# A change to a kernel

A Trainium2 kernel in raw Bass. Each change is traced through the code before it is run; then its result is given, and at the end why.

## The inputs

From the reference program:

~~~python
D_MODEL = 1024
BATCH = 1
SEQ = 1024
DEPTH = 2
N_EVEN = (DEPTH + 1) // 2
N_ODD = DEPTH // 2
NORM_EPS = 1e-5
GLA_HEADS = 4
GLA_DK = 64
GLA_DV = 128
GLA_KEY = GLA_HEADS * GLA_DK
GLA_VAL = GLA_HEADS * GLA_DV
GLA_GATE_RANK = 16
GLA_GATE_NORMALIZER = 16.0
GLA_CHUNK = 64
RWKV_HEADS = 8
RWKV_HEAD = 64
RWKV_W = RWKV_HEADS * RWKV_HEAD
RWKV_DECAY_RANK = 64
RWKV_A_RANK = 64
RWKV_LN_EPS = 64e-5
RWKV_SHIFT = 3 * RWKV_W + RWKV_DECAY_RANK + RWKV_A_RANK
MIX0 = GLA_VAL + RWKV_W
SPLIT0 = [GLA_KEY, 2 * GLA_KEY, 2 * GLA_KEY + GLA_VAL,
          2 * GLA_KEY + GLA_VAL + GLA_GATE_RANK,
          2 * GLA_KEY + GLA_VAL + GLA_GATE_RANK + RWKV_SHIFT]
IN0 = 2 * GLA_KEY + GLA_VAL + GLA_GATE_RANK + RWKV_SHIFT + MIX0
SPLIT_RWKV = [RWKV_W, 2 * RWKV_W, 3 * RWKV_W, 3 * RWKV_W + RWKV_DECAY_RANK]
SWA_Q_HEADS = 16
SWA_KV_HEADS = 4
SWA_GROUP = SWA_Q_HEADS // SWA_KV_HEADS
SWA_HEAD = 64
WINDOW = 128
ROPE_DIMS = SWA_HEAD // 4
ROPE_THETA = 500000.0
def setup_inputs(seed: int = 0) -> dict:
    key = jax.random.key(seed)
    ks = jax.random.split(key, 24)
    f32 = jnp.float32
    nrm = lambda k, s: jax.random.normal(k, s, f32)
    return {
        "x": nrm(ks[0], (BATCH, SEQ, D_MODEL)),
        "norm_w": 1.0 + 0.02 * nrm(ks[1], (DEPTH, D_MODEL)),
        "w_in0": nrm(ks[2], (N_EVEN, D_MODEL, IN0)) * D_MODEL ** -0.5,
        "gla_gk_up": nrm(ks[3], (N_EVEN, GLA_GATE_RANK, GLA_KEY)) * GLA_GATE_RANK ** -0.5,
        "gla_gk_bias": 0.1 * nrm(ks[4], (N_EVEN, GLA_KEY)),
        "gla_norm_w": 1.0 + 0.02 * nrm(ks[5], (N_EVEN, GLA_DV)),
        "rwkv_mu": jax.random.uniform(ks[6], (N_EVEN, RWKV_SHIFT), f32),
        "rwkv_w0": jax.random.uniform(ks[7], (N_EVEN, RWKV_W), f32, -4.0, 1.0),
        "rwkv_w_up": nrm(ks[8], (N_EVEN, RWKV_DECAY_RANK, RWKV_W)) * 0.5 * RWKV_DECAY_RANK ** -0.5,
        "rwkv_a0": 0.2 * nrm(ks[9], (N_EVEN, RWKV_W)),
        "rwkv_a_up": nrm(ks[10], (N_EVEN, RWKV_A_RANK, RWKV_W)) * 0.5 * RWKV_A_RANK ** -0.5,
        "rwkv_k_k": 0.85 + 0.05 * nrm(ks[11], (N_EVEN, RWKV_W)),
        "rwkv_k_a": 1.0 + 0.05 * nrm(ks[12], (N_EVEN, RWKV_W)),
        "rwkv_r_k": 0.1 * nrm(ks[13], (N_EVEN, RWKV_HEADS, RWKV_HEAD)),
        "rwkv_ln_w": 1.0 + 0.02 * nrm(ks[14], (N_EVEN, RWKV_W)),
        "rwkv_ln_b": 0.02 * nrm(ks[15], (N_EVEN, RWKV_W)),
        "w_out0": nrm(ks[16], (N_EVEN, MIX0, D_MODEL)) * MIX0 ** -0.5,
        "w_in1": nrm(ks[17], (N_ODD, D_MODEL, IN1)) * D_MODEL ** -0.5,
        "b_in1": 0.02 * nrm(ks[18], (N_ODD, SWA_QKV)),
        "attn_sinks": 0.5 * nrm(ks[19], (N_ODD, SWA_Q_HEADS)),
        "w_out1": nrm(ks[20], (N_ODD, MIX1, D_MODEL)) * MIX1 ** -0.5,
        "b_out1": 0.02 * nrm(ks[21], (N_ODD, D_MODEL)),
        "final_norm_w": 1.0 + 0.02 * nrm(ks[22], (D_MODEL,)),
    }
def setup_inputs(seed=0):
    import zlib
    import numpy as np
    out = dict(_drawn_inputs(seed))
    spreads = {}
    factors = {'gla_gk_bias': 3.512,
     'gla_norm_w': 101.02,
     'rwkv_w_up': 3.812,
     'rwkv_k_k': 71.96,
     'rwkv_k_a': 2.891,
     'rwkv_ln_w': 128.466,
     'rwkv_ln_b': 118.995,
     'b_in1': 106.64,
     'attn_sinks': 200.0,
     'b_out1': 47.891,
     'final_norm_w': 22.606,
     'rwkv_r_k': 8.0,
     'w_in1': 4.582,
     'w_out1': 4.341}
    for name, (base, spread) in spreads.items():
        noise = np.random.default_rng([zlib.crc32(name.encode()), seed]).standard_normal(out[name].shape)
        drawn = base * np.exp(spread * noise) if base else spread * noise
        out[name] = __import__('jax').numpy.asarray(drawn.astype(out[name].dtype))
    for name, factor in factors.items():
        out[name] = (out[name] * factor).astype(out[name].dtype)
    return out
~~~

## The kernel

This version passes the check below. Parts that the changes do not touch are left out, as marked.

~~~python
from contextlib import ExitStack
import concourse.bass as bass
from concourse import mybir
F = mybir.dt.float32
I32 = mybir.dt.int32
ALU = mybir.AluOpType
ACT = mybir.ActivationFunctionType
AX = mybir.AxisListType
ds = bass.ds
P = 128
T = 1024
D = 1024
KT = D // P
TT = T // P
C = 64
NC = T // C
HB = 512
PAIRS = 4
GP = 2
LEVELS = 6
EPS = 1e-5
# ... lines 22 to 25 left out
Q_TILES = 8
NEG = -1.0e30
# ... lines 28 to 34 left out
NPAR = _at
# ... lines 36 to 42 left out
def trunk(nc, x, w0t, wup, gkup, wout0, w1t, wv1, bv1, wout1, par, bout1, fnorm, ident_d, istack_d, bdones_d,
          maska_d, scan_d, maskd_d, maskb_d, cos_d, sin_d, band_d, out):
    root = ExitStack()
    with root:
        def sb(name, shape, dt=F, ctx=root):
            return ctx.enter_context(nc.sbuf_tensor(name, shape, dt))
        def sem(name):
            return root.enter_context(nc.semaphore(name))
        PS = [root.enter_context(nc.psum_tensor(f"ps{i}", [P, HB], F)) for i in range(8)]
        par_sb = sb("par", [P, NPAR])
        ident = sb("ident", [P, P])
        istack = sb("istack", [P, C])
        small = sb("small", [P, 64])
        def col(name, i=0, n=1):
            return par_sb[:, _COLS[name] + i:_COLS[name] + i + n]
        const_in = sem("const_in")
        const2_in = sem("const2_in")
        row_in = [sem(f"row_in{t}") for t in range(TT)]
        turns = [0]
        norms, norm_sems = [0], {}
# ... lines 63 to 70 stand in the diff
                norm_sems.update((n, sem("norm_" + n)) for n in
                                 "squared rooted inverted scaled turned kept_act kept_dve eps_set".split())
            squared, rooted, inverted, scaled, turned, kept_act, kept_dve, eps_set = norm_sems.values()
            r, g0 = TT * again, 2 * TT * again
            ms, sd, rs, eps = small[:, 0:8], small[:, 8:16], small[:, 16:24], small[:, 24:25]
# ... lines 76 to 82 stand in the diff
                        extra_load(sp)
# ... lines 84 to 92 stand in the diff
                        act.wait_ge(squared, r + t + 1)
                        act.activation(sd[:, t:t + 1], ms[:, t:t + 1], ACT.Sqrt, bias=eps, scale=1.0 / D).then_inc(rooted, 1)
                    act.wait_ge(const_in, 16 * 3)
                    for g in range(1, 16, 2):
                        half, k = divmod(g, KT)
                        act.wait_ge(turned, g0 + g + 1)
                        act.activation(dst[:, k, half * HB:(half + 1) * HB], PS[g % 4][:], ACT.Copy,
                                       scale=col(norm_name, k)).then_inc(kept_act, 1)
# ... lines 101 to 107 stand in the diff
                        dve.tensor_scalar(normed[:, t, :], rows[:, t, :], rs[:, t:t + 1], None, ALU.mult).then_inc(scaled, 1)
                        if t == 3:
                            dve.wait_ge(const_in, 16 * 3)
                    for g in range(0, 16, 2):
                        half, k = divmod(g, KT)
                        dve.wait_ge(turned, g0 + g + 1)
                        dve.tensor_scalar(dst[:, k, half * HB:(half + 1) * HB], PS[g % 4][:], col(norm_name, k), None,
                                          ALU.mult).then_inc(kept_dve, 1)
                @block.tensor
                def _(pe):
# ... lines 118 to 124 stand in the diff
                        for j in range(4):
# ... lines 126 to 225 stand in the diff
    nrm, cum, e2, e1a = (GV[:, i, :] for i in range(4))
    nka, mid = small[:, 32:36], small[:, 40:56]
    tile_bank = [PS[0:2], PS[2:4]]
    tile_done = sem("tile_done")
    tile_kept = sem("tile_kept")
    mixed = sem("mixed")
    xw_tanh = sem("xw_tanh")
    low_done = sem("low_done")
# ... lines 234 to 242 left out
    chain = sem("p0_chain")
# ... lines 244 to 252 left out
    with nc.Block() as block:
        @block.sync
        def _(sp):
            with sp.Fori(1, W0_TILES // 2) as i:
                for n in range(2):
                    sp.wait_ge(tile_done, 2 * i + (n - 1))
                    sp.sem_inc(step, 1)
                    sp.dma_start(WB[:, n], w0t[ds(2 * i + n, 1)].rearrange("o p k c -> (o p) k c")).then_inc(w_in[n], 16)
        @block.tensor
        def _(pe):
            def tile(n, par, turn=None):
                pe.wait_ge(w_in[par], 16 * (n // 2 if turn is None else turn) + 16)
                if not isinstance(n, int) or n >= 2:
                    pe.wait_ge(tile_kept, n - 1)
                for h in range(2):
                    for k in range(KT):
                        last = pe.matmul(tile_bank[par][h][:], WB[:, par, k, :], HN[:, k, h * HB:(h + 1) * HB],
                                         start=(k == 0), stop=(k == KT - 1))
                last.then_inc(tile_done, 1)
            tile(0, 0)
            tile(1, 1)
            pe.wait_ge(const_in, 16 * 4)
# ... lines 275 to 375 left out
            def link(ins):
                count[0] += 1
                ins.then_inc(chain, 1)
                dve.wait_ge(chain, count[0])
# ... lines 380 to 440 left out
def chunks0(nc, sb, sem, ctx, PS, AR, BK, VT, QK, GV, G, GG, small, ident, istack, maska_d, maskd_d, maskb_d):
    def buf(name, shape, dt=F):
        return sb(name, shape, dt, ctx=ctx)
# ... lines 444 to 462 left out
    GQS, GKS = (buf(n, [P, GP, 2, C]) for n in ("GQS", "GKS"))
    GVS = buf("GVS", [P, GP, 2, C])
    GA = buf("GA", [P, GP, 2, C])
    GVT, GS, GO = (buf(n, [P, GP, P]) for n in ("GVT", "GS", "GO"))
# ... lines 467 to 474 left out
    def after(eng, name, n, plain=False):
# ... lines 476 to 481 left out
    with nc.Block() as block:
        @block.sync
        def _(sp):
            sp.dma_start(maska[:], maska_d).then_inc(s["masks_in"], 16)
            sp.dma_start(maskd[:], maskd_d).then_inc(s["masks_in"], 16)
            sp.dma_start(maskb[:], maskb_d).then_inc(s["masks_in"], 16)
# ... lines 488 to 614 left out
        def _(dve):
# ... lines 616 to 632 left out
            def normalise(n):
# ... lines 634 to 640 left out
                for h, rows in halves():
                    ins = dve.tensor_tensor(OB[rows, :, h, :], OC[rows], lsd[rows].unsqueeze(2).to_broadcast([C, PAIRS, C]),
                                            ALU.mult)
                ins.then_inc(s["ob_kept"], 1)
            def body(c, apply=True):
                b = PS[0][:].rearrange("p (q a t) -> p q a t", q=PAIRS, a=2)
                def mask_to(dst, src, kind, done):
                    for h, rows in halves():
                        ins = dve.tensor_tensor(dst[rows, kind, :, h, :], src[rows, :, kind],
# ... lines 650 to 721 left out
        def _(act):
# ... lines 723 to 742 left out
            def body(c, apply=True, last=False):
                if apply:
                    keep_u(c)
                for l in range(1, LEVELS):
# ... lines 747 to 764 left out
                    if l == 4:
# ... lines 766 to 774 left out
                        act.activation(grs, gss, ACT.Sqrt, scale=1.0 / P, bias=geps).then_inc(s["g_rooted"], 1)
                after(act, "g_ot", c + 1)
                keep(GV[:, :, ds(c * C, C)], PS[7][:, 0:GP * P].rearrange("p (q t) -> p q t", t=C), "g_out_kept")
            act.wait_ge(s["joints_set"], 1)
            act.wait_ge(s["staged_zero"], 1)
            stage_a(0)
            body(0, apply=False)
            with act.Fori(1, NC - 1) as c:
                body(c)
            body(NC - 1, last=True)
            keep_u(NC)
            root(NC)
# ... lines 787 to 910 stand in the diff
    chain = sem("p1_chain")
    step = sem("p1_step")
    bqs = small[:, 32:40]
    swap = [8 + i for i in range(8)] + list(range(8)) + list(range(16, 32))
# ... lines 915 to 922 stand in the diff
                    sp.sem_inc(step, 1)
                    sp.dma_start(W1[:, n], w1t[ds(2 * i + n, 1)].rearrange("o p k c -> (o p) k c")).then_inc(w_in[n], 16)
        @block.tensor
        def _(pe):
            pe.wait_ge(rope_in, 64)
            for t in range(TT):
                if t >= 2:
                    pe.wait_ge(v_kept, t - 1)
                for k in range(KT):
                    last = pe.matmul(PS[4 + t % 2][:, 0:256], HN[:, k, t * P:(t + 1) * P], WV[:, k, :],
                                     start=(k == 0), stop=(k == KT - 1))
                last.then_inc(v_done, 1)
            def tile(n, par, turn):
                pe.wait_ge(w_in[par], 16 * turn + 16)
                if not isinstance(n, int):
                    pe.wait_ge(tile_kept, n - 1)
                for h in range(2):
                    for k in range(KT):
                        last = pe.matmul(PS[2 * par + h][:], W1[:, par, k, :], HN[:, k, h * HB:(h + 1) * HB],
                                         start=(k == 0), stop=(k == KT - 1))
                last.then_inc(tile_done, 1)
# ... lines 944 to 949 left out
        def _(act):
            def keep(n, dst, func, **kw):
                act.wait_ge(tile_done, n + 1)
                for h in range(2):
                    ins = act.activation(dst[:, h * HB:(h + 1) * HB], PS[2 * (n % 2) + h][:], func, **kw)
                ins.then_inc(tile_kept, 1)
            act.wait_ge(bq, 1)
            for j in range(Q_TILES):
                keep(W1_Q + j, QT[:, j, :], ACT.Identity, scale=GLA_SCALE, bias=bqs[:, j:j + 1])
            for j in range(2):
                keep(W1_K + j, KTT[:, j, P:], ACT.Identity, bias=col("b_k", j))
            for j in range(KT):
                keep(W1_GATE + j, SG1[:, j, :], ACT.Silu)
        @block.vector
        def _(dve):
            count = [0]
            def link(ins):
                count[0] += 1
                ins.then_inc(chain, 1)
                dve.wait_ge(chain, count[0])
            dve.tensor_scalar(bqs, col("b_q", 0, 8), GLA_SCALE, None, ALU.mult).then_inc(bq, 1)
            dve.memset(KTT[:, :, 0:P], 0.0)
            dve.memset(V1[:, 0, :], 0.0)
            dve.wait_ge(rope_in, 64)
            for t in range(TT):
                dve.wait_ge(v_done, t + 1)
                dve.tensor_tensor(V1[:, t + 1, :], PS[4 + t % 2][:, 0:256], BV[:], ALU.add).then_inc(v_kept, 1)
            for j in range(Q_TILES + 2):
                x = QT[:, j, :] if j < Q_TILES else KTT[:, j - Q_TILES, P:]
                dve.wait_ge(tile_kept, j + 1)
                link(dve.stream_shuffle(SW[:], x, swap))
# ... lines 981 to 1000 stand in the diff
    STEPS = Q_TILES * NB
    with nc.Block() as block:
        def after(eng, name, n, plain=False):
            if not isinstance(n, int) or n > 0:
                eng.wait_ge(s[name], n)
                if plain:
                    eng.sem_inc(s["step"], 1)
        def there(i, count):
            return not isinstance(i, int) or 0 <= i < count
        def over_blocks(eng, body, drain=True):
            for n in range(2):
                body(n, n, 0, range(Q_TILES))
            with eng.Fori(1, NB // 2) as i:
                for n in range(2):
                    body(2 * i + n, n, i, range(Q_TILES))
            if drain:
# ... lines 1017 to 1028 stand in the diff
                after(pe, "scored", g - 1)
                for a in range(2):
                    rows = slice(a * C, (a + 1) * C)
                    last = pe.matmul(PS[2 * (j % 2) + a][:, 0:2 * P], QS[rows, u, j, :], KS2[rows, u, j // 4, :],
                                     start=True, stop=True)
                last.then_inc(s["s_prod"], 1)
            def turn_probs(t, j):
                after(pe, "exped", t + 1)
                after(pe, "pt_kept", t - 1)
                for a in range(2):
                    for b in range(2):
                        last = pe.transpose(PS[4 + j % 2][:, (2 * a + b) * P:(2 * a + b + 1) * P],
                                            PR[:, j % 2, a, b * P:(b + 1) * P], ident[:])
                last.then_inc(s["turned"], 1)
            def values(t, j, n, half):
# ... lines 1044 to 1046 left out
                for a in range(2):
                    kv = 2 * (j // 4) + a
                    for b in range(2):
                        last = pe.matmul(PS[6 + j // HT][:, (j % HT) * P + a * C:(j % HT) * P + (a + 1) * C],
# ... lines 1051 to 1053 left out
                last.then_inc(s["pv_done"], 1)
            def turn_output(half, b):
                after(pe, "o_kept", half + 1)
                for j in range(HT):
                    last = pe.transpose(PS[6 + b][:, j * P:(j + 1) * P], OS[:, HT * b + j, :], ident[:])
                last.then_inc(s["o_turned"], 1)
# ... lines 1060 to 1075 left out
        def _(act):
            def body(n, u, turn, steps):
                for j in steps:
                    g = Q_TILES * n + j
                    if not there(g, STEPS):
                        continue
                    after(act, "scored", g + 1)
                    after(act, "turned", g - 1)
                    for a in range(2):
                        h = 2 * j + a
                        ins = act.activation(PR[:, j % 2, a, :], SC[:, j % 2, a, :], ACT.Exp, scale=-1.0, bias=nm[:, h:h + 1],
                                             accum_out=rs[:, h:h + 1])
                    ins.then_inc(s["exped"], 1)
                    if j % HT == HT - 1:
                        half, hs = 2 * n + j // HT, slice(2 * (j + 1 - HT), 2 * (j + 1))
                        after(act, "es_in", half + 1)
                        act.activation(es[:, hs], es[:, hs], ACT.Exp).then_inc(s["es_exp"], 1)
            over_blocks(act, body)
        @block.vector
        def _(dve):
            def heads(b):
                return slice(2 * HT * b, 2 * HT * (b + 1))
            def mask_and_max(g, j, first):
# ... lines 1099 to 1105 left out
                ins.then_inc(s["scored"], 1)
            def sink_logits(half, b):
                after(dve, "scored", HT * (half + 1))
                dve.tensor_tensor(es[:, heads(b)], nm[:, heads(b)], nsink[:, heads(b)], ALU.subtract
                                  ).then_inc(s["es_in"], 1)
            def keep_probs(t, j):
                after(dve, "turned", t + 1)
                after(dve, "pv_done", t - 1)
                dve.tensor_copy(PT[:, j % 2].rearrange("p a k -> p (a k)"), PS[4 + j % 2][:]).then_inc(s["pt_kept"], 1)
            def denominators(half, b):
                after(dve, "es_exp", half + 1)
                dve.tensor_tensor(es[:, heads(b)], es[:, heads(b)], rs[:, heads(b)], ALU.add).then_inc(s["es_added"], 1)
                dve.wait_ge(s["es_added"], half + 1)
                dve.reciprocal(es[:, heads(b)], es[:, heads(b)]).then_inc(s["es_ready"], 1)
            def divide(half, b):
                after(dve, "es_ready", half + 1)
                after(dve, "pv_done", HT * (half + 1))
                dve.tensor_tensor(OS[:, HT * b:HT * (b + 1), :].rearrange("p j (a v) -> p (j a) v", a=2),
                                  PS[6 + b][:].rearrange("p (h v) -> p h v", v=C),
                                  es[:, heads(b)].unsqueeze(2).to_broadcast([P, 2 * HT, C]), ALU.mult
                                  ).then_inc(s["o_kept"], 1)
            def gate(half, b, n):
                after(dve, "o_turned", half + 1)
                sg = SG1[:, HT * b:HT * (b + 1), ds(n * P, P)]
                dve.tensor_tensor(sg, sg, PS[6 + b][:].rearrange("p (j q) -> p j q", j=HT), ALU.mult
                                  ).then_inc(s["gated"], 1)
            def body(n, u, turn, steps):
                for j in steps:
                    g, half = Q_TILES * n + j, 2 * n + j // HT
# ... lines 1135 to 1137 left out
                            sink_logits(half, j // HT)
                    if there(g - 2, STEPS):
                        keep_probs(g - 2, (j - 2) % Q_TILES)
                    if j % HT == 1 and there(half - 1, 2 * NB):
                        denominators(half - 1, 1 - j // HT)
                    if j % HT == HT - 1 and there(half - 1, 2 * NB):
                        divide(half - 1, 1 - j // HT)
                    if j % HT == 1 and there(half - 2, 2 * NB):
# ... lines 1146 to 1152 stand in the diff
    f = {k: np.ascontiguousarray(v) for k, v in inputs.items()}
    def tiles(w, cols):
        out = np.zeros((len(cols), P, KT, P), np.float32)
        for i, c in enumerate(cols):
            out[i, :, :, :len(c)] = w[:, c].reshape(KT, P, len(c)).transpose(1, 0, 2)
        return out
    def run(a, n=P):
        return list(range(a, a + n))
# ... lines 1161 to 1165 left out
    w0t = tiles(f["w_in0"][0], cols)
# ... lines 1167 to 1173 left out
    w1t = tiles(w1, [order[i * P:(i + 1) * P] for i in range(8)] + [run(kq + i * P) for i in range(2)]
                + [[gq1 + o for o in order[i * P:(i + 1) * P]] for i in range(8)])
    wv1 = np.ascontiguousarray(w1[:, vq:vq + 256].reshape(KT, P, 256).transpose(1, 0, 2))
    wout0 = np.ascontiguousarray(f["w_out0"][0].reshape(KT, P, D).transpose(1, 0, 2))
    wout1 = np.ascontiguousarray(f["w_out1"][0][order].reshape(KT, P, D).transpose(1, 0, 2))
    wup = np.zeros((P, 2, PAIRS * P), np.float32)
    wup[:C, 0], wup[C:, 1] = f["rwkv_w_up"][0], f["rwkv_a_up"][0]
    wup = wup.reshape(P, 2 * PAIRS * P)
    b_in = f["b_in1"][0]
# ... lines 1183 to 1189 left out
    par = np.zeros((P, NPAR), np.float32)
# ... lines 1191 to 1196 left out
    ident = np.eye(P, dtype=np.float32)
    istack = (t[:, None] == np.arange(C)).astype(np.float32)
    bdones = (h[:, None] == h[None, :]).astype(np.float32)
    cc = np.arange(C)
    maska = np.stack([t[:, None] < cc, t[:, None] <= cc], 1).astype(np.float32)
    scanm = np.broadcast_to((np.arange(T) % C != 0).astype(np.float32), (P, T)).copy()
# ... lines 1203 to 1222 left out
    band = np.stack([np.where(inside & (j >= P), 0.0, NEG), np.where(inside, 0.0, NEG)], 1).astype(np.float32)
# ... lines 1224 to 1243 left out
~~~

## The check

Each version is built for the chip and then run in the instruction-level simulator with its race detector on. The run must end, and the outputs must be finite and agree with the reference within bounds. A version can fail by a data race, a semaphore race, a deadlock, NaN or inf, wrong values, a read of memory that it has not written, or a refusal by the build. The simulator fills memory that was never written with NaN and refuses most reads of bytes that still belong to an earlier tile.

## Change 1, to the kernel above

~~~diff
--- before.py
+++ after.py
@@ -63,8 +63,8 @@
         def row_turn():
             turns[0] += 1
             return turns[0]
-        def norm_transpose(rows, normed, scratch, dst, norm_name, load=None, extra_load=None, next_loads=None):
-            turn = row_turn()
+        def norm_transpose(rows, normed, scratch, dst, norm_name, load=None, extra_load=None):
+            turn = row_turn() if load is not None else 0
             again = norms[0]
             norms[0] += 1
             if not again:
@@ -76,7 +76,7 @@
             with nc.Block() as block:
                 @block.sync
                 def _(sp):
-                    if load is not None:
+                    if rows is not None:
                         for t in range(TT):
                             sp.dma_start(rows[:, t, :], load[:, t, :]).then_inc(row_in[t], 16)
                     if extra_load:
@@ -84,9 +84,8 @@
                 @block.scalar
                 def _(act):
                     act.wait_ge(eps_set, again + 1)
-                    for t in range(TT):
-                        if load is not None:
-                            act.wait_ge(row_in[t], 16 * turn)
+                    for t in range(TT if rows is not None else 0):
+                        act.wait_ge(row_in[t], 16 * turn)
                         if t:
                             act.wait_ge(squared, r + t)
                         act.activation(scratch, rows[:, t, :], ACT.Square, accum_out=ms[:, t:t + 1]).then_inc(squared, 1)
@@ -101,7 +100,7 @@
                 @block.vector
                 def _(dve):
                     dve.memset(eps, EPS).then_inc(eps_set, 1)
-                    for t in range(TT):
+                    for t in range(TT if rows is not None else 0):
                         dve.wait_ge(rooted, r + t + 1)
                         dve.reciprocal(rs[:, t:t + 1], sd[:, t:t + 1]).then_inc(inverted, 1)
                         dve.wait_ge(inverted, r + t + 1)
@@ -118,7 +117,7 @@
                     pe.wait_ge(const_in, 16 * 3)
                     for g in range(16):
                         half, k = divmod(g, KT)
-                        if g % KT == 0:
+                        if g % KT == 0 and rows is not None:
                             pe.wait_ge(scaled, r + 4 * half + 4)
                         if g >= 4:
                             pe.wait_ge(kept_act if g % 2 else kept_dve, r + (g - 4) // 2 + 1)
@@ -126,100 +125,81 @@
                             last = pe.transpose(PS[g % 4][:, j * P:(j + 1) * P],
                                                 normed[:, 4 * half + j, k * P:(k + 1) * P], ident[:])
                         last.then_inc(turned, 1)
-        layer0 = ExitStack()
-        with layer0:
-            AR = sb("AR", [P, 2, PAIRS, T], ctx=layer0)
-            BK = sb("BK", [P, 2, PAIRS, T], ctx=layer0)
-            VT = sb("VT", [P, PAIRS, T], ctx=layer0)
-            QK = sb("QK", [P, 2, GP, T], ctx=layer0)
-            GV = sb("GV", [P, 4, T], ctx=layer0)
-            SG = sb("SG", [P, KT, T], ctx=layer0)
-            bdones = sb("bdones", [P, P], ctx=layer0)
-            G = sb("G", [P, PAIRS, NC], ctx=layer0)
-            GG = sb("GG", [P, GP, NC], ctx=layer0)
-            half1 = ExitStack()
-            with half1:
-                HN = sb("HN", [P, KT, T], ctx=half1)
-                WB = sb("WB", [P, 2, KT, P], ctx=half1)
-                scanm = sb("scanm", [P, T], ctx=half1)
-                RAW = sb("RAW", [P, 2, T + 1], ctx=half1)
-                wup_sb = VT[:, 3, :]
-                gk_sb = sb("gk_sb", [16, 256], ctx=half1)
-                w_in = [sem("w_in0"), sem("w_in1")]
-                def const_loads(sp):
-                    for n in range(2):
-                        sp.dma_start(WB[:, n], w0t[n]).then_inc(w_in[n], 16)
-                    sp.dma_start(bdones[:], bdones_d).then_inc(const2_in, 16)
-                    sp.dma_start(scanm[:], scan_d).then_inc(const2_in, 16)
-                    sp.dma_start(gk_sb[:], gkup).then_inc(const2_in, 16)
-                    sp.dma_start(wup_sb, wup).then_inc(const2_in, 16)
-                with nc.Block() as block:
-                    @block.sync
-                    def _(sp):
-                        sp.dma_start(par_sb[:], par).then_inc(const_in, 16)
-                        sp.dma_start(ident[:], ident_d).then_inc(const_in, 16)
-                        sp.dma_start(istack[:], istack_d).then_inc(const_in, 16)
-                x_rows = AR[:, :, :, :].rearrange("p a b t -> p (a b) t")
-                norm_transpose(x_rows, x_rows, BK[:, 0, 0, :], HN, "norm0",
-                               load=x.rearrange("(t p) d -> p t d", p=P), extra_load=const_loads)
-                project0(nc, sem, PS, HN, WB, wup_sb, gk_sb, RAW, scanm, AR, BK, VT, QK, GV, SG, bdones, G, GG,
-                         small, w0t, col, const2_in, w_in)
-            loop = ExitStack()
-            with loop:
-                chunks0(nc, sb, sem, loop, PS, AR, BK, VT, QK, GV, G, GG, small, ident, istack, maska_d, maskd_d,
-                        maskb_d)
-            tail = ExitStack()
-            with tail:
-                mix0(nc, sb, sem, tail, PS, AR, BK, VT, GV, SG, bdones, col)
-            H1 = sb("H1", [P, TT, D], ctx=layer0)
-            WO = BK[:, :, :, :].rearrange("p a b t -> p (a b) t")
-            XR = AR[:, :, :, :].rearrange("p a b t -> p (a b) t")
-            out_project(nc, sem, "o0", PS, SG, WO, XR, H1, wout0, x.rearrange("(t p) d -> p t d", p=P), None,
-                        row_in=row_in, turn=row_turn())
-            h1_dram = nc.dram_tensor("h1_dram", (P, TT, D), F, kind="Internal").ap()
-            h1_out = sem("h1_out")
+        AR = sb("AR", [P, 2, PAIRS, T])
+        BK = sb("BK", [P, 2, PAIRS, T])
+        VQ = sb("VQ", [P, KT, T])
+        VT = VQ[:, 0:PAIRS, :]
+        QK = VQ[:, PAIRS:, :].rearrange("p (a q) t -> p a q t", a=2)
+        GV = sb("GV", [P, 4, T])
+        SG = sb("SG", [P, KT, T])
+        bdones = sb("bdones", [P, P])
+        G = sb("G", [P, PAIRS, NC])
+        GG = sb("GG", [P, GP, NC])
+        ar_tiles, bk_tiles = (b[:, :, :, :].rearrange("p a b t -> p (a b) t") for b in (AR, BK))
+        half1 = ExitStack()
+        with half1:
+            HN = sb("HN", [P, KT, T], ctx=half1)
+            WB = sb("WB", [P, 2, KT, P], ctx=half1)
+            scanm = sb("scanm", [P, T], ctx=half1)
+            RAW = sb("RAW", [P, 2, T + 1], ctx=half1)
+            wup_sb = VT[:, 3, :]
+            gk_sb = sb("gk_sb", [16, 256], ctx=half1)
+            w_in = [sem("w_in0"), sem("w_in1")]
+            def const_loads(sp):
+                for n in range(2):
+                    sp.dma_start(WB[:, n], w0t[n]).then_inc(w_in[n], 16)
+                sp.dma_start(bdones[:], bdones_d).then_inc(const2_in, 16)
+                sp.dma_start(scanm[:], scan_d).then_inc(const2_in, 16)
+                sp.dma_start(gk_sb[:], gkup).then_inc(const2_in, 16)
+                sp.dma_start(wup_sb, wup).then_inc(const2_in, 16)
             with nc.Block() as block:
                 @block.sync
                 def _(sp):
-                    sp.dma_start(h1_dram, H1[:]).then_inc(h1_out, 16)
-                    sp.wait_ge(h1_out, 16)
-        layer1 = ExitStack()
-        with layer1:
-            H = sb("H", [P, TT, D], ctx=layer1)
-            QT = sb("QT", [P, Q_TILES, T], ctx=layer1)
-            KTT = sb("KTT", [P, 2, T + P], ctx=layer1)
-            V1 = sb("V1", [P, TT + 1, 256], ctx=layer1)
-            SG1 = sb("SG1", [P, KT, T], ctx=layer1)
-            HN1 = sb("HN1", [P, KT, T], ctx=layer1)
-            proj = ExitStack()
-            with proj:
-                W1 = sb("W1", [P, 2, KT, P], ctx=proj)
-                COS = sb("COS", [P, T], ctx=proj)
-                SIN = sb("SIN", [P, T], ctx=proj)
-                SW = sb("SW", [P, T], ctx=proj)
-                WV = sb("WV", [P, KT, 256], ctx=proj)
-                BV = sb("BV", [P, 256], ctx=proj)
-                rope_in = sem("rope_in")
-                def rope_loads(sp):
-                    sp.dma_start(COS[:], cos_d).then_inc(rope_in, 16)
-                    sp.dma_start(SIN[:], sin_d).then_inc(rope_in, 16)
-                    sp.dma_start(WV[:], wv1).then_inc(rope_in, 16)
-                    sp.dma_start(BV[:], bv1).then_inc(rope_in, 16)
-                norm_transpose(H, QT, SG1[:, 0, :], HN1, "norm1", load=h1_dram, extra_load=rope_loads)
-                project1(nc, sem, PS, HN1, W1, COS, SIN, SW, WV, BV, QT, KTT, V1, SG1, small, w1t,
-                         col, rope_in)
-            att = ExitStack()
-            with att:
-                attend(nc, sb, sem, att, PS, QT, KTT, V1, SG1, band_d, small, col, ident)
-            outp = ExitStack()
-            with outp:
-                WO1 = HN1
-                BO = sb("BO", [P, D], ctx=outp)
-                FN = sb("FN", [P, D], ctx=outp)
-                SQ = sb("SQ", [P, D], ctx=outp)
-                out_project(nc, sem, "o1", PS, SG1, WO1, H, QT, wout1, None, (BO, bout1),
-                            dict(fn=FN, fnorm=fnorm, small=small, scratch=SQ[:],
-                                 out=out.rearrange("(t p) d -> p t d", p=P)))
+                    sp.dma_start(par_sb[:], par).then_inc(const_in, 16)
+                    sp.dma_start(ident[:], ident_d).then_inc(const_in, 16)
+                    sp.dma_start(istack[:], istack_d).then_inc(const_in, 16)
+            norm_transpose(ar_tiles, ar_tiles, BK[:, 0, 0, :], HN, "norm0",
+                           load=x.rearrange("(t p) d -> p t d", p=P), extra_load=const_loads)
+            project0(nc, sem, PS, HN, WB, wup_sb, gk_sb, RAW, scanm, AR, BK, VT, QK, GV, SG, bdones, G, GG,
+                     small, w0t, col, const2_in, w_in)
+        wo_in = sem("wo_in")
+        loop = ExitStack()
+        with loop:
+            chunks0(nc, sb, sem, loop, PS, AR, BK, VT, QK, GV, G, GG, small, ident, istack, maska_d, maskd_d,
+                    maskb_d)
+        H1 = sb("H1", [P, TT, D])
+        COS, SIN, SW, BO, FN, SQ = (sb(n, [P, T]) for n in ("COS", "SIN", "SW", "BO", "FN", "SQ"))
+        BV = sb("BV", [P, 256])
+        band = sb("band", [P, 2, 2 * P])
+        W1, WV = (GV[:, 2 * i:2 * i + 2, :].rearrange("p a t -> p (a t)") for i in range(2))
+        W1 = W1.rearrange("p (n k c) -> p n k c", n=2, k=KT)
+        WV = WV.rearrange("p (k c) -> p k c", k=KT)
+        rope_in, later_in = sem("rope_in"), sem("later_in")
+        w1_in = [sem("p1_w_in0"), sem("p1_w_in1")]
+        def next_loads(sp):
+            sp.dma_start(WV, wv1).then_inc(rope_in, 16)
+            for n in range(2):
+                sp.dma_start(W1[:, n], w1t[n]).then_inc(w1_in[n], 16)
+            for dst, src in ((COS, cos_d), (SIN, sin_d), (BV, bv1)):
+                sp.dma_start(dst[:], src).then_inc(rope_in, 16)
+            for dst, src in ((band, band_d), (BO, bout1), (FN, fnorm)):
+                sp.dma_start(dst[:], src).then_inc(later_in, 16)
+        mix_and_out_project(nc, sem, PS, AR, BK, VT, GV, SG, bdones, col, small, wout0,
+                            x.rearrange("(t p) d -> p t d", p=P), ar_tiles, bk_tiles, H1, VQ, SQ, wo_in, row_in,
+                            row_turn(), next_loads)
+        HN1, QT, SG1 = bk_tiles, ar_tiles, VQ
+        space = SG[:, :, :].rearrange("p k t -> p (k t)")
+        KTT = space[:, 0:2 * (T + P)].rearrange("p (j t) -> p j t", j=2)
+        space = space[:, 2 * (T + P):]
+        V1 = space[:, 0:(TT + 1) * 256].rearrange("p (t v) -> p t v", v=256)
+        space = space[:, (TT + 1) * 256:]
+        norm_transpose(None, VQ, None, HN1, "norm1")
+        project1(nc, sem, PS, HN1, W1, COS, SIN, SW, WV, BV, QT, KTT, V1, SG1, small, w1t, col, rope_in, w1_in)
+        wo1_in = sem("wo1_in")
+        attend(nc, sb, sem, root, PS, QT, KTT, V1, SG1, band, later_in, small, col, ident, space, GV,
+               HN1, wout1, wo1_in)
+        out_project(nc, sem, PS, SG1, HN1, H1, QT, (BO, FN), small, SQ[:], out.rearrange("(t p) d -> p t d", p=P),
+                    wo1_in)
 def project0(nc, sem, PS, HN, WB, wup_sb, gk_sb, RAW, scanm, AR, BK, VT, QK, GV, SG, bdones, G, GG, small, w0t,
              col, const_in, w_in):
     mixd, kmix, kk, sq = (QK[:, i // 2, i % 2, :] for i in range(4))
@@ -787,124 +767,160 @@
             keep_output(NC)
 def dense(bank, n):
     return bank[:, 0:n * C].rearrange("p (q t) -> p q t", t=C)
-def mix0(nc, sb, sem, ctx, PS, AR, BK, VT, GV, SG, bdones, col):
-    rk_done = sem("m0_rk")
-    summed = sem("m0_sum")
-    chain = sem("m0_chain")
-    read = sem("m0_read")
+def mix_and_out_project(nc, sem, PS, AR, BK, VT, GV, SG, bdones, col, small, w_dram, x_dram, XR, W, H1, normed_rows,
+                        scratch, w_in, row_in, turn, next_loads):
+    names = ("rk summed affine bonus chain gla_gated gated done added squared rooted inverted normed eps_set")
+    s = {n: sem("m_" + n) for n in names.split()}
+    AHEAD = 3
+    ms, sd, rs, eps = small[:, 0:8], small[:, 8:16], small[:, 16:24], small[:, 24:25]
     with nc.Block() as block:
+        @block.sync
+        def _(sp):
+            for h in range(2):
+                sp.dma_start(W[:, 0:4, h * HB:(h + 1) * HB], w_dram[:, 0:4, h * HB:(h + 1) * HB]).then_inc(w_in, 16)
+            sp.wait_ge(s["rk"], PAIRS)
+            sp.dma_start(W[:, 4:8, :], w_dram[:, 4:8, :]).then_inc(w_in, 16)
+            sp.wait_ge(s["gated"], PAIRS)
+            for t in range(TT):
+                sp.dma_start(XR[:, t, :], x_dram[:, t, :]).then_inc(row_in[t], 16)
+            next_loads(sp)
         @block.tensor
         def _(pe):
+            def products(t, ks):
+                for h in range(2):
+                    for k in ks:
+                        last = pe.matmul(PS[2 * (t % 4) + h][:], SG[:, k, t * P:(t + 1) * P], W[:, k, h * HB:(h + 1) * HB],
+                                         start=(k == 0), stop=(k == KT - 1))
+                return last
+            def sums(p):
+                pe.wait_ge(s["rk"], p + 1)
+                if p:
+                    pe.wait_ge(s["bonus"], p)
+                for h in range(2):
+                    last = pe.matmul(PS[6 + h][:], bdones[:], AR[:, 1, p, h * HB:(h + 1) * HB], start=True, stop=True)
+                last.then_inc(s["summed"], 1)
+            pe.wait_ge(w_in, 32)
+            pe.wait_ge(s["gla_gated"], 1)
+            for t in range(AHEAD):
+                products(t, range(4))
+                sums(t)
+            sums(PAIRS - 1)
+            pe.wait_ge(w_in, 48)
+            pe.wait_ge(s["gated"], PAIRS)
+            for t in range(TT):
+                if t >= 4:
+                    pe.wait_ge(s["added"], t - 3)
+                products(t, range(4, KT) if t < AHEAD else range(KT)).then_inc(s["done"], 1)
+        @block.scalar
+        def _(act):
             for p in range(PAIRS):
-                pe.wait_ge(rk_done, p + 1)
-                if p >= 2:
-                    pe.wait_ge(read, p - 1)
-                for h in range(2):
-                    last = pe.matmul(PS[2 * (p % 2) + h][:], bdones[:], AR[:, 1, p, h * HB:(h + 1) * HB],
-                                     start=True, stop=True)
-                last.then_inc(summed, 1)
+                o = AR[:, 0, p, :]
+                act.activation(o, o, ACT.Identity, scale=col("ln_w", p), bias=col("ln_b", p)).then_inc(s["affine"], 1)
+            act.wait_ge(s["eps_set"], 1)
+            for t in range(TT):
+                act.wait_ge(s["added"], t + 1)
+                if t:
+                    act.wait_ge(s["squared"], t)
+                act.activation(scratch[:], H1[:, t, :], ACT.Square, accum_out=ms[:, t:t + 1]).then_inc(s["squared"], 1)
+                act.wait_ge(s["squared"], t + 1)
+                act.activation(sd[:, t:t + 1], ms[:, t:t + 1], ACT.Sqrt, bias=eps, scale=1.0 / D).then_inc(s["rooted"], 1)
         @block.vector
         def _(dve):
             count = [0]
             def link(ins):
                 count[0] += 1
-                ins.then_inc(chain, 1)
-                dve.wait_ge(chain, count[0])
+                ins.then_inc(s["chain"], 1)
+                dve.wait_ge(s["chain"], count[0])
+            dve.memset(eps, EPS).then_inc(s["eps_set"], 1)
+            for j in range(4):
+                ins = dve.scalar_tensor_tensor(out=SG[:, j, :], in0=GV[:, j, :], scalar=col("gla_norm"),
+                                               in1=SG[:, j, :], op0=ALU.mult, op1=ALU.mult)
+            ins.then_inc(s["gla_gated"], 1)
             for p in range(PAIRS):
                 r = AR[:, 1, p, :]
                 dve.scalar_tensor_tensor(out=r, in0=r, scalar=col("r_k", p), in1=BK[:, 1, p, :], op0=ALU.mult,
-                                         op1=ALU.mult).then_inc(rk_done, 1)
-            for j in range(4):
-                dve.scalar_tensor_tensor(out=SG[:, j, :], in0=GV[:, j, :], scalar=col("gla_norm"), in1=SG[:, j, :],
-                                         op0=ALU.mult, op1=ALU.mult)
+                                         op1=ALU.mult).then_inc(s["rk"], 1)
             for p in range(PAIRS):
                 o = AR[:, 0, p, :]
-                link(dve.tensor_scalar(o, o, col("ln_w", p), col("ln_b", p), ALU.mult, ALU.add))
-                dve.wait_ge(summed, p + 1)
+                dve.wait_ge(s["summed"], p + 1)
                 for h in range(2):
                     v = VT[:, p, h * HB:(h + 1) * HB]
-                    ins = dve.tensor_tensor(v, v, PS[2 * (p % 2) + h][:], ALU.mult)
-                ins.then_inc(read, 1)
-                dve.wait_ge(read, p + 1)
+                    ins = dve.tensor_tensor(v, v, PS[6 + h][:], ALU.mult)
+                ins.then_inc(s["bonus"], 1)
+                dve.wait_ge(s["bonus"], p + 1)
+                dve.wait_ge(s["affine"], p + 1)
                 link(dve.tensor_tensor(o, o, VT[:, p, :], ALU.add))
-                link(dve.tensor_tensor(SG[:, 4 + p, :], SG[:, 4 + p, :], o, ALU.mult))
-def out_project(nc, sem, tag, PS, A, W, R, dst, w_dram, r_dram, bias, final=None, row_in=None, turn=0):
-    w_in, b_in = sem(f"{tag}_w_in"), sem(f"{tag}_b_in")
-    done = sem(f"{tag}_done")
-    biased = sem(f"{tag}_biased")
-    added = sem(f"{tag}_added")
-    squared, rooted = sem(f"{tag}_squared"), sem(f"{tag}_rooted")
-    chain, normed, stored = sem(f"{tag}_chain"), sem(f"{tag}_normed"), sem(f"{tag}_stored")
+                dve.tensor_tensor(SG[:, 4 + p, :], SG[:, 4 + p, :], o, ALU.mult).then_inc(s["gated"], 1)
+            def norm(t):
+                dve.wait_ge(s["rooted"], t + 1)
+                dve.reciprocal(rs[:, t:t + 1], sd[:, t:t + 1]).then_inc(s["inverted"], 1)
+                dve.wait_ge(s["inverted"], t + 1)
+                dve.tensor_scalar(normed_rows[:, t, :], H1[:, t, :], rs[:, t:t + 1], None, ALU.mult
+                                  ).then_inc(s["normed"], 1)
+            dve.wait_ge(s["gated"], PAIRS)
+            for t in range(TT):
+                dve.wait_ge(row_in[t], 16 * turn)
+                dve.wait_ge(s["done"], t + 1)
+                for h in range(2):
+                    ins = dve.tensor_tensor(H1[:, t, h * HB:(h + 1) * HB], PS[2 * (t % 4) + h][:],
+                                            XR[:, t, h * HB:(h + 1) * HB], ALU.add)
+                ins.then_inc(s["added"], 1)
+                if t:
+                    norm(t - 1)
+            norm(TT - 1)
+def out_project(nc, sem, PS, A, W, R, dst, tables, small, scratch, out, w_in):
+    BO, FN = tables
+    names = "done biased added squared rooted chain normed stored"
+    s = {n: sem("o1_" + n) for n in names.split()}
+    ms, sd, eps = (small[:, i:j] for i, j in ((0, 8), (8, 16), (24, 25)))
     with nc.Block() as block:
         @block.sync
         def _(sp):
-            for k in range(KT):
-                sp.dma_start(W[:, k, :], w_dram[:, k, :]).then_inc(w_in, 16)
-            if bias:
-                sp.dma_start(bias[0][:], bias[1]).then_inc(b_in, 16)
-            if final:
-                sp.dma_start(final["fn"][:], final["fnorm"]).then_inc(b_in, 16)
-            if r_dram is not None:
-                for t in range(TT):
-                    sp.dma_start(R[:, t, :], r_dram[:, t, :]).then_inc(row_in[t], 16)
-            if final:
-                for t in range(TT):
-                    sp.wait_ge(normed, t + 1)
-                    sp.dma_start(final["out"][:, t, :], dst[:, t, :]).then_inc(stored, 16)
-                sp.wait_ge(stored, 16 * TT)
+            for t in range(TT):
+                sp.wait_ge(s["normed"], t + 1)
+                sp.dma_start(out[:, t, :], dst[:, t, :]).then_inc(s["stored"], 16)
+            sp.wait_ge(s["stored"], 16 * TT)
         @block.tensor
         def _(pe):
-            pe.wait_ge(w_in, 16 * KT)
+            pe.wait_ge(w_in, 16)
             for t in range(TT):
                 if t >= 4:
-                    pe.wait_ge(added, t - 3)
+                    pe.wait_ge(s["added"], t - 3)
                 for h in range(2):
                     for k in range(KT):
                         last = pe.matmul(PS[2 * (t % 4) + h][:], A[:, k, t * P:(t + 1) * P], W[:, k, h * HB:(h + 1) * HB],
                                          start=(k == 0), stop=(k == KT - 1))
-                last.then_inc(done, 1)
+                last.then_inc(s["done"], 1)
         @block.gpsimd
         def _(pool):
-            if bias:
-                pool.wait_ge(b_in, 32)
-                for t in range(TT):
-                    pool.tensor_tensor(R[:, t, :], R[:, t, :], bias[0][:], ALU.add).then_inc(biased, 1)
+            for t in range(TT):
+                pool.tensor_tensor(R[:, t, :], R[:, t, :], BO[:], ALU.add).then_inc(s["biased"], 1)
         @block.scalar
         def _(act):
-            if final:
-                ms, sd, eps = (final["small"][:, i:j] for i, j in ((0, 8), (8, 16), (24, 25)))
-                for t in range(TT):
-                    act.wait_ge(added, t + 1)
-                    act.activation(final["scratch"], dst[:, t, :], ACT.Square, accum_out=ms[:, t:t + 1]).then_inc(squared, 1)
-                    act.wait_ge(squared, t + 1)
-                    act.activation(sd[:, t:t + 1], ms[:, t:t + 1], ACT.Sqrt, bias=eps, scale=1.0 / D).then_inc(rooted, 1)
+            for t in range(TT):
+                act.wait_ge(s["added"], t + 1)
+                act.activation(scratch, dst[:, t, :], ACT.Square, accum_out=ms[:, t:t + 1]).then_inc(s["squared"], 1)
+                act.wait_ge(s["squared"], t + 1)
+                act.activation(sd[:, t:t + 1], ms[:, t:t + 1], ACT.Sqrt, bias=eps, scale=1.0 / D).then_inc(s["rooted"], 1)
         @block.vector
         def _(dve):
             def finish(t):
-                sd = final["small"][:, 8 + t:9 + t]
-                dve.wait_ge(rooted, t + 1)
-                dve.reciprocal(sd, sd).then_inc(chain, 1)
-                dve.wait_ge(chain, t + 1)
-                dve.scalar_tensor_tensor(out=dst[:, t, :], in0=dst[:, t, :], scalar=sd, in1=final["fn"][:], op0=ALU.mult,
-                                         op1=ALU.mult).then_inc(normed, 1)
-            if final:
-                dve.wait_ge(b_in, 32)
+                dve.wait_ge(s["rooted"], t + 1)
+                dve.reciprocal(sd[:, t:t + 1], sd[:, t:t + 1]).then_inc(s["chain"], 1)
+                dve.wait_ge(s["chain"], t + 1)
+                dve.scalar_tensor_tensor(out=dst[:, t, :], in0=dst[:, t, :], scalar=sd[:, t:t + 1], in1=FN[:],
+                                         op0=ALU.mult, op1=ALU.mult).then_inc(s["normed"], 1)
             for t in range(TT):
-                if bias:
-                    dve.wait_ge(biased, t + 1)
-                if r_dram is not None:
-                    dve.wait_ge(row_in[t], 16 * turn)
-                dve.wait_ge(done, t + 1)
+                dve.wait_ge(s["biased"], t + 1)
+                dve.wait_ge(s["done"], t + 1)
                 for h in range(2):
                     ins = dve.tensor_tensor(dst[:, t, h * HB:(h + 1) * HB], PS[2 * (t % 4) + h][:],
                                             R[:, t, h * HB:(h + 1) * HB], ALU.add)
-                ins.then_inc(added, 1)
-                if final and t:
+                ins.then_inc(s["added"], 1)
+                if t:
                     finish(t - 1)
-            if final:
-                finish(TT - 1)
-def project1(nc, sem, PS, HN, W1, COS, SIN, SW, WV, BV, QT, KTT, V1, SG1, small, w1t, col, rope_in):
-    w_in = [sem("p1_w_in0"), sem("p1_w_in1")]
+            finish(TT - 1)
+def project1(nc, sem, PS, HN, W1, COS, SIN, SW, WV, BV, QT, KTT, V1, SG1, small, w1t, col, rope_in, w_in):
     tile_done, tile_kept = sem("p1_tile_done"), sem("p1_tile_kept")
     v_done, v_kept = sem("p1_v_done"), sem("p1_v_kept")
     bq = sem("p1_bq")
@@ -915,8 +931,6 @@
     with nc.Block() as block:
         @block.sync
         def _(sp):
-            for n in range(2):
-                sp.dma_start(W1[:, n], w1t[n]).then_inc(w_in[n], 16)
             with sp.Fori(1, W1_TILES // 2) as i:
                 for n in range(2):
                     sp.wait_ge(tile_done, 2 * i + (n - 1))
@@ -981,20 +995,19 @@
                 link(dve.tensor_tensor(SW[:], SW[:], SIN[:], ALU.mult))
                 link(dve.tensor_tensor(x, x, COS[:], ALU.mult))
                 link(dve.tensor_tensor(x, x, SW[:], ALU.add))
-def attend(nc, sb, sem, ctx, PS, QT, KTT, V1, SG1, band_d, small, col, ident):
-    def buf(name, shape, dt=F):
-        return sb(name, shape, dt, ctx=ctx)
+def attend(nc, sb, sem, ctx, PS, QT, KTT, V1, SG1, band, band_in, small, col, ident, space, space2, next_w, w_dram,
+           next_w_in):
+    def part(free, n):
+        return free[:, n * Q_TILES * P:(n + 1) * Q_TILES * P]
     NB = T // P
-    band = buf("band", [P, 2, 2 * P])
-    QS = buf("QS", [P, 2, Q_TILES, P])
-    KS2 = buf("KS2", [P, 2, 2, 2 * P])
-    SC = buf("SC", [P, 2, 2, 2 * P])
-    PR = buf("PR", [P, 2, 2, 2 * P])
-    PT = buf("PT", [P, 2, 2, 2 * P])
-    OS = buf("OS", [P, Q_TILES, P])
-    nm, rs, es = buf("nm", [P, 16]), buf("rs_", [P, 16]), buf("es", [P, 16])
-    nsink = buf("nsink", [P, 16])
-    names = ("band_in q_in0 q_in1 s_prod scored exped turned pt_kept pv_done o_kept o_turned gated es_in es_exp "
+    space2 = space2[:, :, :].rearrange("p k t -> p (k t)")
+    QS = space[:, 0:2 * Q_TILES * P].rearrange("p (u j q) -> p u j q", u=2, j=Q_TILES)
+    KS2 = part(space, 2).rearrange("p (u j k) -> p u j k", u=2, j=2)
+    SC, PR, PT = (part(space2, n).rearrange("p (u a k) -> p u a k", u=2, a=2) for n in range(3))
+    OS = part(space2, 3).rearrange("p (j q) -> p j q", j=Q_TILES)
+    nm, rs, es = (sb(n, [P, 16], F, ctx=ctx) for n in ("nm", "rs_", "es"))
+    nsink = sb("nsink", [P, 16], F, ctx=ctx)
+    names = ("q_in0 q_in1 s_prod scored exped turned pt_kept pv_done o_kept o_turned gated es_in es_exp "
              "es_added es_ready step setup")
     s = {n: sem("a_" + n) for n in names.split()}
     HT = Q_TILES // 2
@@ -1017,12 +1030,12 @@
                 body(NB, 0, 0, range(HT + 2))
         @block.sync
         def _(sp):
-            sp.dma_start(band[:], band_d).then_inc(s["band_in"], 16)
             def body(n, u, turn, steps):
                 after(sp, "s_prod", Q_TILES * (n - 1), plain=True)
                 sp.dma_start(QS[:, u], QT[:, :, ds(n * P, P)]).then_inc(s[f"q_in{u}"], 16)
                 sp.dma_start(KS2[:, u], KTT[:, :, ds(n * P, 2 * P)]).then_inc(s[f"q_in{u}"], 16)
             over_blocks(sp, body, drain=False)
+            sp.dma_start(next_w[:], w_dram).then_inc(next_w_in, 16)
         @block.tensor
         def _(pe):
             def scores(g, j, u):
@@ -1146,7 +1159,7 @@
                         gate(half - 2, j // HT, n - 1)
             dve.tensor_scalar(nsink[:], col("sinks", 0, 16), -1.0, None, ALU.mult).then_inc(s["setup"], 1)
             dve.wait_ge(s["setup"], 1)
-            dve.wait_ge(s["band_in"], 16)
+            dve.wait_ge(band_in, 48)
             over_blocks(dve, body)
 def _layout(inputs):
     import numpy as np
~~~

### Trace

1. The diff, in order.
 - `norm_transpose`: takes `rows=None`, skips the row work then, and takes a row turn only when it loads.
 - Buffers: VT and QK become slices of VQ. H1 stays on chip and `h1_dram` goes. COS, SIN, SW, BO, FN, SQ, BV and band are allocated after `chunks0`. W1 and WV lie in GV; KTT, V1, QS and KS2 in SG; SC, PR, PT and OS in GV; QT in AR; HN1 in BK; SG1 in VQ.
 - `mix_and_out_project`: replaces `mix0` and the first `out_project`, with banks 0-7, `wo_in`, `row_in` and `m_` semaphores.
 - `out_project`: specialised to the last layer; its weight and table loads move earlier.
 - `project1`: the first two weight loads move to `next_loads`.
 - `attend`: uses borrowed space, `later_in` at 48, and loads `next_w` at the end.

2. `norm_transpose`, second call. `again` = 1, r = 8, g0 = 16. For g = 4 the PE waits `kept_dve` >= 9, and for g = 15 `kept_act` >= 14. The first call left both at 8, and this call takes them to 16. `eps_set` reaches 2, which ACT awaits. `normed` = VQ was filled by `norm(t)` in the previous block. These counts hold.

3. Space, per partition. AR, BK, VQ and SG take 32768 each and GV 16384: 147456 bytes. bdones, G and GG take 896; ident, istack and small 1024. H1 takes 32768, six tables 24576, BV 1024 and band 2048: 60416. The four [P, 16] tensors add 256, giving 210048. The Trainium skill (SBUF) leaves about 208 KiB, so about 2,800 bytes remain for par, or about 700 columns. NPAR is not printed, but the named columns number around a hundred. The earlier total with HN, WB, scanm and RAW is about 204000. Space holds.

4. Borrowed shapes. SG has 8192 elements: KTT 2*1152 = 2304, V1 9*256 = 2304, remainder 3584. QS needs 2048 and KS2 1024, ending at 3072. GV has 4096: W1 2048 and WV 2048, later four parts of 1024. All fit and none overlap while live. QT over AR, HN1 over BK and SG1 over VQ are written in later blocks than the old readers.

5. PSUM in the mix. Partial products for t = 0, 1, 2 open groups in banks 0-5 with k = 0..3. `sums` uses banks 6 and 7. The resumed trips use k = 4..7 with start false, so they add. t = 3 takes banks 6 and 7 only after `gated` >= 4, hence after every `bonus` read. t = 4 reuses banks 0 and 1 after `added` >= 1, and t = 7 reuses 6 and 7 after `added` >= 4. Can `sums` deadlock? sums(0) needs `rk` 1. sums(3) needs `bonus` 3, which needs `summed` 3, already issued. No cycle.

6. Row loads. XR over AR starts after `gated` >= 4. That implies `bonus` 4, thus `summed` 4 and the PE's AR reads, as well as ACT's `affine` 4. `row_in[t]` had 16 from turn 1, and turn 2 awaits 32, with one DMA per semaphore. `norm(t)` writes VQ after the VT work, on the same engine behind `chain` waits. That is closed by `dve.wait_ge(s["gated"], PAIRS)`.

7. The weight loads in the mix. SP issues two DMAs for `W[:, 0:4, ...]`, each `.then_inc(w_in, 16)`. It then executes `sp.wait_ge(s["rk"], PAIRS)` and issues the third, `W[:, 4:8, :]`, also `.then_inc(w_in, 16)`. The bytes are safe: BK[:, 1] was last read by the four `rk` instructions.

8. The waits on that semaphore are `pe.wait_ge(w_in, 32)` before the first products and `pe.wait_ge(w_in, 48)` later. Question: does the third DMA start only once the first two have landed? `rk` is raised by VectorE right after the four `gla_gated` multiplies, and neither group waits for `w_in` or for the PE. SP itself never waits for `w_in`. So `rk` = 4 is reachable with both first loads in flight, and the third is then in flight beside them.

9. The value 32 can be made of the first and third loads' increments, or of partial counts from all three. The Trainium skill (DMA) says completion is not FIFO per issuing engine, and warns that two DMAs in flight sharing one semaphore let a wait pass before the earlier one has landed. The PE would then read W[:, 0:4] early. The wait at 48 is the full total and is sound, but it comes after the early products. Nothing orders the third increment against the wait at 32.

10. Other shared counts. `rope_in` has WV, COS, SIN and BV, awaited at 64, the full total. `later_in` has three and is awaited at 48. `w1_in[n]` has one each, and the loop's next load waits for `tile_done` >= 2i + n - 1, which follows the PE's wait on the same parity. `wo1_in` has one. None has a partial wait beside a later load in flight.

11. The next loads. GV is overwritten by WV and W1 after `gated` >= 4, later than the GV reads of the gating. BO and FN are awaited through `later_in` by VectorE in `attend`, before the next block uses them. HN1 receives `wout1` in `attend`, where nothing reads it, and the PE later awaits 16. H1 as R and QT as `dst` are distinct. eps is rewritten in the second `norm_transpose` and is untouched by bqs at 32:40.

12. Weighing. Operands, space, banks and aliases close. The fault in steps 7 to 9 is structural: three unordered increments can meet a wait for two. The unordered read of W follows from the same gap, but the semaphore finding comes first. Some doubt remains on whether the detector treats the loads of one SP queue as ordered. The forecast is a semaphore race on `wo_in`.

Verdict before the run: it fails with a semaphore race (chance of passing: 24 in 100).

### Result

The version failed with a semaphore race.

~~~text
SemaphoreRace: SP (I-2092) increments semaphore 144:wo_in from 32 to 48 and is not ordered after PE (I-2114)'s wait for it >= 32, which can be met by SP (I-2089) (incremented it to 16), SP (I-2090) (incremented it to 32) and also by SP (I-2090) (incremented it to 32) and this update: on hardware the wait may pass after either.
~~~

## Trying a fix

Steps 7 to 9 found it. SP's I-2089 and I-2090 are the two half-width loads; the unnamed update from 32 to 48 is the third load of `W`, and PE's I-2114 is `pe.wait_ge(w_in, 32)`. The third load needs ordering after both earlier increments.

~~~diff
--- before.py
+++ after.py
@@ -780,4 +780,5 @@
                 sp.dma_start(W[:, 0:4, h * HB:(h + 1) * HB], w_dram[:, 0:4, h * HB:(h + 1) * HB]).then_inc(w_in, 16)
             sp.wait_ge(s["rk"], PAIRS)
+            sp.wait_ge(w_in, 32)
             sp.dma_start(W[:, 4:8, :], w_dram[:, 4:8, :]).then_inc(w_in, 16)
             sp.wait_ge(s["gated"], PAIRS)
~~~

SP now issues the third load only after both first increments, so that increment is ordered behind those the PE's wait counts, and 32 can mean only the first two loads. No deadlock arises: those loads are issued before the wait and depend on nothing later. No count or space changes. The remaining risk is a second fault in the later blocks, which the failed run never completed; the printed counts there agree. Chance of passing: 85 in 100.

The patched version passed the check.

The patched version passed, so ordering the third load behind the first two increments suffices here; it was not run on a chip. The patch cures the fault: at the PE's wait for 32, only the first two loads can have counted. It gives up the overlap of the third load with the first two, but keeps its overlap with the early products. The message does name the update that the try calls unnamed: it is SP's I-2092. Nor is the order after both earlier increments the only cure: ordering the third load after the PE's wait would do, and so would a semaphore of its own.

## Why change 1 failed

The deciding rule is in the message, and the Trainium skill's DMA page agrees: completion is not FIFO per issuing engine, and a later DMA's engine completions can fill the count while an earlier one is unfinished. The replaced `out_project` was protected by `pe.wait_ge(w_in, 16 * KT)`, its full total.

On a chip the early products of the failing version could read stale `W[:, 0:4]` bytes: a real hazard by that rule (not run).

The trace in hindsight. The forecast before the failing run was right. Steps 7 to 9 decided it and hold. Step 3 fitted par into the remaining bytes by a guess, "around a hundred" columns, because NPAR is left out, and it did not total the `chunks0` buffers. The failing version reached the race check, so space did not stop it at the build, and the patched version passed. The doubt in step 12, whether loads on one SP queue count as ordered, is settled: for this wait the checker does not treat them so.

To carry over. When a load is split so that compute starts on the first part, compare each wait with the total its semaphore can reach while later loads may be in flight. A wait below that total needs its own semaphore, or something that holds the later load until the wait has passed or until the increments it counts have landed.
